# A change to a kernel

A Trainium2 kernel in raw Bass. Each change is traced through the code before it is run; then its result is given, and at the end why.

## The inputs

From the reference program:

~~~python
D_MODEL = 1024
BATCH = 1
SEQ = 256
DEPTH = 2
MIX_WIDTH = D_MODEL
POOL_WIDTH = MIX_WIDTH // 2
POOL_WINDOWS = (2, 4, 8, 16)
N_POOL_GROUPS = len(POOL_WINDOWS)
POOL_GROUP = POOL_WIDTH // N_POOL_GROUPS
ATTN_WIDTH = MIX_WIDTH - POOL_WIDTH
HEAD_DIM = 64
N_HEADS = ATTN_WIDTH // HEAD_DIM
N_KV_HEADS = 2
GQA_GROUP = N_HEADS // N_KV_HEADS
WINDOW = 128
BLOCK = 128
Q_OFF = POOL_WIDTH
K_OFF = Q_OFF + N_HEADS * HEAD_DIM
V_OFF = K_OFF + N_KV_HEADS * HEAD_DIM
IN_WIDTH = V_OFF + N_KV_HEADS * HEAD_DIM
N_KEYS = 128
N_EXPERTS = N_KEYS * N_KEYS
PEER_HEADS = 8
PEER_TOPK = 16
D_KEY = 256
D_HALF = D_KEY // 2
PEER_CHUNK = 128
RMS_EPS = 1e-6
N_MOD = 6
FOX_HEADS = 8
FOX_HEAD_DIM = 64
FOX_WIDTH = FOX_HEADS * FOX_HEAD_DIM
MLA_HEADS = 8
MLA_NOPE_DIM = 64
MLA_ROPE_DIM = 32
MLA_V_DIM = 64
MLA_WIDTH = MLA_HEADS * MLA_V_DIM
D_MIX = FOX_WIDTH + MLA_WIDTH
Q_LORA_RANK = 256
KV_LORA_RANK = 128
ROPE_THETA = 10000.0
Q_BLOCK = 128
N_GROUPS = 8
EXPERTS_PER_GROUP = 4
def setup_inputs(seed=0):
    out = dict(first_inputs(seed))
    for name, value in second_inputs(seed + 1).items():
        if name != "x":
            out[name + "_2"] = value
    return out
def setup_inputs(seed=0):
    import zlib
    import numpy as np
    out = dict(_drawn_inputs(seed))
    spreads = {}
    factors = {'q_norm_g': 3.276,
     'k_norm_g': 3.165,
     'q_norm_2': 5.29,
     'fox_out_norm_2': 2.86,
     'ffn_norm_2': 2.965,
     'final_norm_2': 2.823}
    for name, (base, spread) in spreads.items():
        noise = np.random.default_rng([zlib.crc32(name.encode()), seed]).standard_normal(out[name].shape)
        drawn = base * np.exp(spread * noise) if base else spread * noise
        out[name] = __import__('jax').numpy.asarray(drawn.astype(out[name].dtype))
    for name, factor in factors.items():
        out[name] = (out[name] * factor).astype(out[name].dtype)
    return out
~~~

## The kernel

This version passes the check below. Parts that the changes do not touch are left out, as marked.

~~~python
from contextlib import ExitStack
from math import pi
import concourse.bass as bass
from concourse import mybir
F32 = mybir.dt.float32
BF16 = mybir.dt.bfloat16
I32 = mybir.dt.int32
U32 = mybir.dt.uint32
ALU = mybir.AluOpType
ACT = mybir.ActivationFunctionType
AX = mybir.AxisListType.X
P = 128
D = 1024
KT = D // P
T = 256
TT = T // P
DEPTH = 2
EPS = 1e-6
MASKED = -1e30
LOWEST = -3.0e38
POOL = 512
WINDOWS = (2, 4, 8, 16)
HD = 64
NH = 8
NKV = 2
IN_A = 1280
NKEY = 128
NEXP = NKEY * NKEY
PH = 8
TOPK = 16
SLOTS = PH * TOPK
IN_B = 1960
REST = IN_B - 3 * 512
QL, KVL, ROPE = 256, 128, 32
DK = HD + ROPE
NG, EPG = 8, 4
NE = NG * EPG
DE = 256
CHUNK = 4096
NCHUNK = 4
RING = 4
EXP_F = 3 * KT * DE
EXP_RING = 4
BT = 64
NB = NE
NX = 8
NBX = NB + NX
NQ = 4
HQ = PH // NQ
NBANK = 6
def psum_jobs():
    jobs, order, count = {}, [], {"v": 0, "s": 0}
    def add(name, who):
        jobs[name] = (len(order), len(order) % NBANK, who, count[who])
        order.append(name)
        count[who] += 1
# ... lines 57 to 59 left out
        for tt in range(TT):
# ... lines 61 to 67 left out
        for tt in range(TT):
            add(("mix", l, tt), "v")
        for tt in range(TT):
# ... lines 71 to 73 left out
        for tt in range(TT):
# ... lines 75 to 80 left out
        for tt in range(TT):
# ... lines 82 to 89 left out
        for tt in range(TT):
# ... lines 91 to 95 left out
        for tt in range(TT):
# ... lines 97 to 100 left out
        for tt in range(TT):
            add(("fv", l, tt), "s")
        for tt in range(TT):
            add(("rest", l, tt), "v")
        for tt in range(TT):
            add(("cT", l, tt), "s")
        for tt in range(TT):
# ... lines 108 to 117 left out
        for tt in range(TT):
# ... lines 119 to 123 left out
        for tt in range(TT):
            for half in range(2):
                add(("fhT", l, tt, half), "s")
        for tt in range(TT):
# ... lines 128 to 130 left out
def attention_jobs(add, kind, l):
    for tt in range(TT):
        for b in range(2 * (tt + 1)):
            add((kind + "sc", l, tt, b), "v")
    for tt in range(TT):
        for b in range(2 * (tt + 1)):
            add((kind + "pT", l, tt, b), "s")
        add((kind + "pv", l, tt), "v")
def first_head(b, per):
    return b // 2 * 2 * per + b % 2
MIXER_CHUNKS = ("in0 ada ada in1 ada in2 ada ada ada out0 out1 ada ada ada wq0 ada wq1 ada ada wq2 wq3").split()
def weight_chunks():
    chunks, order, count = {}, [], {"v": 0, "p": 0}
    def add(name, who):
        chunks[name] = (len(order), len(order) % NCHUNK, who, count[who])
        order.append(name)
        count[who] += 1
# ... lines 148 to 168 left out
):
    J, JORDER = psum_jobs()
    CH, CORDER = weight_chunks()
    with ExitStack() as ctx:
        def sb(name, n, dt=F32):
            return ctx.enter_context(nc.sbuf_tensor(name, [P, n], dt))
        def sem(name):
            return ctx.enter_context(nc.semaphore(name))
# ... lines 177 to 179 left out
        X = sb("X", TT * D)[:].rearrange("p (t d) -> p t d", t=TT)
        HR = sb("HR", TT * D)[:].rearrange("p (t d) -> p t d", t=TT)
        HTF = sb("HT", KT * T)[:]
        HT = HTF.rearrange("p (k t) -> p k t", k=KT)
        HTB = HTF[:, 0:KT * 2 * BT].rearrange("p (k t) -> p k t", k=KT)
        JKT = sb("JK", 512)
        JUNK = JKT[:].bitcast(BF16)
        TMP = JKT[:]
        IDENT = sb("IDENT", P)[:]
        ONES = sb("ONES", P)[:]
        IDX = sb("IDX", TT * SLOTS, I32)[:].rearrange("p (t s) -> p t s", t=TT)
        GATE = sb("GATE", TT * SLOTS)[:].rearrange("p (t s) -> p t s", t=TT)
        SSQ = sb("SSQ", 32)[:]
        RT = sb("RT", 32)[:]
        RS = sb("RS", 32)[:]
        SV = sb("SV", 6 * 16)[:].rearrange("p (a t h) -> p a t h", a=6, t=TT)
        MX, NM, DEN, RD, SE, EXS = (SV[:, i] for i in range(6))
        SINK = sb("SINK", NH)[:]
        COND = sb("COND", KT)[:]
        EPST = sb("EPST", 1)[:]
        IOTA = sb("IOTA", TOPK)[:]
        COS = sb("COS", TT * 16)[:].rearrange("p (t f) -> p t f", t=TT)
        SIN = sb("SIN", TT * 16)[:].rearrange("p (t f) -> p t f", t=TT)
        STAGE = sb("STAGE", RING, I32)[:]
        DOT = sb("DOT", RING)[:]
        ACTV = sb("ACTV", RING)[:]
        SLOT = sb("SLOT", 2 * BT)[:]
        PLAN = sb("PLAN", 16, I32)[:]
        RW = sb("RW", 64)[:]
        def view(buf, at, pattern, **kw):
            n = 1
            for v in kw.pop("shape"):
                n *= v
            return buf[:, at:at + n].rearrange(pattern, **kw)
        G0 = NCHUNK * CHUNK
        ring = [arena[:, s * CHUNK:(s + 1) * CHUNK] for s in range(NCHUNK)]
        def g3(at, a, b, buf=arena, base=G0):
            return buf[:, base + at:base + at + a * b].rearrange("p (a b) -> p a b", a=a)
        NGAIN = g3(0, 2, D)
        ZEROS = arena[:, G0 + 4096:G0 + 4096 + NX * BT // P * D]
        PROJ = g3(0, TT, IN_A)
        KD = arena[:, G0 + 2560:G0 + 3072].rearrange("p (t k u d) -> p t k u d", t=TT, k=NKV, u=2)
        QT = g3(3072, 4, T)
        KTA = g3(4096, NKV, T)
        S_A = [g3(4608, NH, P), g3(5632, NH, T)]
        PT_A = arena[:, G0 + 7680:G0 + 9728].rearrange("p (k h q) -> p k h q", k=2, h=NH)
        POOLT = g3(7680, 4, T)
        QSQ = arena[:, G0 + 5632:G0 + 6912]
        MIXG = arena[:, G0 + 10240:G0 + 11264]
        PSC = arena[:, G0 + 11264:G0 + 11776]
        SUBK = g3(11776, 2, NKEY)
        SUBT = g3(6144, 2, NKEY)
        QTP = g3(0, 16, T)
        SS = [g3(4096, 16, NKEY), g3(8704, 16, NKEY)]
        OH = arena[:, G0 + 10752:G0 + 11264].rearrange("p (h k c) -> p h k c", h=HQ, k=TOPK)
        CAND = g3(11264, HQ, 256)
# ... lines 236 to 238 left out
        GU = g3(0, RING, D)
        GV = g3(4096, RING, D)
        DIAG = g3(8192, RING, P)
        MODL = [mod[:, l * 6144:(l + 1) * 6144] for l in range(DEPTH)]
        def mrow(l, i):
            return MODL[l][:, i * D:(i + 1) * D]
        BIAS = small[:, 0:2048].rearrange("p (h s) -> p h s", h=NH)
        MT = small[:, 2048:3584].rearrange("p (g t) -> p g t", g=4)
        POOLW = small[:, 3584:4096].rearrange("p (g d) -> p g d", g=4)
        QKG = small[:, 4096:4224]
        UQ = small[:, 0:1536].rearrange("p (k n) -> p k n", k=2)
        UKV = small[:, 1536:2560]
        FN = small[:, 2560:3584]
        ON = mod[:, 0:1024]
        FINAL = mod[:, 1024:2048]
        QG = mod[:, 2048:2304]
        KG = mod[:, 2304:2432]
        BFB = mod[:, 2432:2440]
        GR = mod[:, 2440:2760].rearrange("p (k n) -> p k n", k=KT)
        FQT = g3(2760, 4, T, mod, 0)
        FKT = g3(3784, 4, T, mod, 0)
        FV = g3(4808, TT, 512, mod, 0)
        R = g3(5832, TT, REST, mod, 0)
        CT = g3(6680, 3, T, mod, 0)
        QM = mod[:, 7448:8984].rearrange("p (t h d) -> p t h d", t=TT, h=NH)
        KM = mod[:, 8984:10520].rearrange("p (t h d) -> p t h d", t=TT, h=NH)
        UTRI = g3(10520, TT, T, mod, 0)
        CMASK = mod[:, 11032:11288]
        RTMP = mod[:, 11288:12288]
        YO = g3(7448, 2, D // 2, mod, 0)
        GUO = g3(8472, 2, DE, mod, 0)
        SG = mod[:, 10264:10520].rearrange("p (b j t) -> p b j t", b=2, j=2)
        HH = mod[:, 8984:9240].rearrange("p (b j t) -> p b j t", b=2, j=2)
        SEL = mod[:, 9240:9752].rearrange("p (b t s) -> p b t s", b=2, t=TT)
        EQ = mod[:, 9752:10264].rearrange("p (t k s) -> p t k s", t=TT, k=2)
        YG = g3(8192, 2 * TT, D)
        ENUM = RW[:, 16:48]
        GK = RW[:, 4:8].rearrange("p (t k) -> p t k", t=TT)
        DREL = RW[:, 8:12].rearrange("p (t k) -> p t k", t=TT)
        DESTI = RW[:, 12:16].bitcast(I32)
        KV = arena[:, G0:G0 + 2048].rearrange("p (t h d) -> p t h d", t=TT, h=NH)
        QMT = g3(2048, NH, T)
        LFB = arena[:, G0 + 2048:G0 + 4096].rearrange("p (t h q) -> p t h q", t=TT, h=NH)
        KMT = g3(4096, NH, T)
        S_B = [g3(6144, NH, P), g3(7168, NH, T)]
        PT_B = arena[:, G0 + 9216:G0 + 11264].rearrange("p (k h q) -> p k h q", k=2, h=NH)
        SQB = arena[:, G0 + 7168:G0 + 9216]
        AN = mod[:, 2760:3784]
        ONEHOT = RTMP[:, 500:628].rearrange("p (k t e) -> p k t e", k=2, t=TT)
        PICKS = RTMP[:, 630:694].rearrange("p (t e) -> p t e", t=TT)
        EXP = [arena[:, at:at + EXP_F] for at in (0, 2 * CHUNK, 2 * CHUNK + EXP_F, 2 * CHUNK + 2 * EXP_F)]
        WG = [slot[:, 0:2048].rearrange("p (k f) -> p k f", k=KT) for slot in EXP]
        WU = [slot[:, 2048:4096].rearrange("p (k f) -> p k f", k=KT) for slot in EXP]
        WD = [slot[:, 4096:6144].rearrange("p (j d) -> p j d", j=2) for slot in EXP]
        PS = ctx.enter_context(nc.psum_tensor("PS", [P, 8, 512], F32))
        PO = PS[:, NBANK:NBANK + 2, :]
        psum_ready = sem("psum_ready")
        evac = {"v": sem("evac_by_vector"), "s": sem("evac_by_scalar")}
        vector_step = sem("vector_step")
        scalar_step = sem("scalar_step")
        pool_step = sem("pool_step")
# ... lines 300 to 305 left out
        consts_ready = sem("consts_ready")
# ... lines 307 to 312 left out
        root_ready = sem("root_ready")
        rows_ready = sem("rows_ready")
# ... lines 315 to 361 left out
        def bank(name):
            return PS[:, J[name][1], :]
        def arrived(eng, name):
            eng.wait_ge(psum_ready, J[name][0] + 1)
        def taken(eng, name):
            eng.wait_ge(evac[J[name][2]], J[name][3] + 1)
        def loaded(eng, name):
            n, slot = CH[name][:2]
            eng.wait_ge(chunk_loaded[slot], 16 * (n // NCHUNK + 1))
        def row(ap, n):
            return ap.partition_broadcast(n)
        def if_extra(eng, l, extra, none):
            eng.wait_ge(plan_ready, 2 * l + 1)
            n = eng.value_load(PLAN[0:1, NX:NX + 1], min_val=0, max_val=NX)
            with eng.If(n > 0):
                extra()
            with eng.Else():
                none()
        def blocks(eng, l, body, flush, extra_counts):
            def run(first, count):
                for s in range(EXP_RING):
                    body(first, s, s)
                if count > 2:
                    with eng.Fori(first + 1, first + count) as i:
                        for s in range(EXP_RING):
                            body(i, s, EXP_RING)
                else:
                    for s in range(EXP_RING):
                        body(first + 1, s, EXP_RING)
                flush(first + count - 1, EXP_RING - 1)
            def none():
                for which, each in extra_counts:
                    eng.wait_ge(which, each * (l * NBX + NB))
                    eng.sem_inc(which, each * NX)
            run(0, NB // EXP_RING)
            if_extra(eng, l, lambda: run(NB // EXP_RING, NX // EXP_RING), none)
        def before(i, s, n):
            return (i, s - n) if s >= n else (i - 1, s - n + EXP_RING)
        Y = nc.dram_tensor("expert_rows", [NBX * BT, D], F32, kind="Internal").ap()
# ... lines 401 to 403 left out
            def source(name):
                kind, l, c = name[:3]
                if kind == "ada":
                    return w_ada[l, name[3] * 256:(name[3] + 1) * 256, c * 2048:(c + 1) * 2048]
                w = {"in": w_in, "out": w_out, "wq": peer_wq, "bin": w_in_2, "bout": w_o_2}[kind]
                return w[l, :, c * 512:min((c + 1) * 512, w.shape[2])]
# ... lines 410 to 430 left out
                    def expert(e, s):
                        sp.dma_start(EXP[s][:, 0:2048], wg[bass.ds(e, 1)][0]).then_inc(expert_loaded[s], 16)
                        sp.dma_start(EXP[s][:, 2048:4096], wu[bass.ds(e, 1)][0]).then_inc(expert_loaded[s], 16)
                        sp.dma_start(WD[s], wd[bass.ds(e, 1)][0]).then_inc(expert_loaded[s], 16)
# ... lines 435 to 445 left out
                    def extra():
                        for x in range(NX):
                            e = sp.value_load(PLAN[0:1, x:x + 1], min_val=0, max_val=NE - 1)
                            sp.wait_ge(down_done, l * NBX + NB + x - EXP_RING + 1)
                            expert(e + l * NE, x % EXP_RING)
                    def none():
                        for s in range(EXP_RING):
                            sp.wait_ge(expert_loaded[s], 48 * (l * NBX + NB) // EXP_RING)
                            sp.sem_inc(expert_loaded[s], 48 * NX // EXP_RING)
# ... lines 455 to 459 left out
        def _(pool):
            steps = [0]
            def go(ins):
                steps[0] += 1
                ins.then_inc(pool_step, 1)
            def sync():
                pool.wait_ge(pool_step, steps[0])
            def params(src_dst):
                for dst, src in src_dst:
                    pool.dma_start(dst, src).then_inc(params_loaded, 16)
            go(pool.memset(MODL[0][:, 0:3072], 0.0))
            sync()
            pool.wait_ge(acc_zeroed, 1)
            pool.dma_start(MODL[0][0:1, :], b_ada[0:1, :]).then_inc(bada_loaded, 16)
            go(pool.memset(mod[:, 6144:DEPTH * 6144], 0.0))
            go(pool.memset(ZEROS, 0.0))
            sync()
            pool.wait_ge(bada_loaded, 16)
            for l in range(1, DEPTH):
                pool.dma_start(MODL[l][0:1, :], b_ada[l:l + 1, :]).then_inc(bada_loaded, 16)
            pool.dma_start(NGAIN[:, 0], row(norm1_g[0], P)).then_inc(gains_loaded, 16)
            pool.dma_start(NGAIN[:, 1], row(norm2_g[0], P)).then_inc(gains_loaded, 16)
            pool.dma_start(Y[NB * BT:NBX * BT].rearrange("(p r) d -> p (r d)", p=P), ZEROS).then_inc(rows_cleared, 16)
            go(pool.memset(IDENT, 0.0))
# ... lines 484 to 524 left out
            def params_of_b(l):
                with nc.allow_non_contiguous_dma(reason="small parameter vectors"):
                    params([
                        (AN, row(attn_norm_2[l], P)), (FN, row(ffn_norm_2[l], P)),
                        (BFB, row(b_f_2[l], P)), (QG, row(q_norm_2[l], P)), (KG, row(kv_norm_2[l], P)),
                        (ON[:, 0:512], row(fox_out_norm_2[l], P)), (ON[:, 512:1024], row(mla_out_norm_2[l], P)),
                        (UQ, w_uq_2[l].rearrange("(k p) n -> p k n", p=P)), (UKV, w_ukv_2[l]),
                        (GR[:, :, 0:NG], w_group_2[l].rearrange("(p k) n -> p k n", k=KT)),
                        (GR[:, :, NG:NG + NE], w_router_2[l].rearrange("(p k) n -> p k n", k=KT)),
                    ])
            for l in range(DEPTH):
# ... lines 536 to 544 left out
                for tt in range(TT):
                    pool.wait_ge(idx_ready, NQ * (l * TT + tt + 1))
                    arrived(pool, ("s", l, TT - 1, NQ - 1))
                    if tt == 0 and l + 1 < DEPTH:
                        pool.dma_start(HTF[:, 0:D], row(norm1_g[l + 1], P)).then_inc(gains_loaded, 16)
                        pool.dma_start(HTF[:, D:2 * D], row(norm2_g[l + 1], P)).then_inc(gains_loaded, 16)
                    base = (l * TT + tt) * SLOTS
                    def gather(i, s):
                        pool.wait_ge(u_loaded[s], i * 16 + (base // RING) * 16) if (base or not isinstance(i, int)) else None
                        pool.wait_ge(v_loaded[s], i * 16 + (base // RING) * 16) if (base or not isinstance(i, int)) else None
                        pool.wait_ge(dot_ready, i * RING + (base + s + 1))
                        pool.wait_ge(expert_added, i * RING + (base + s + 1))
                        pool.tensor_copy(STAGE[:, s:s + 1], IDX[:, tt, bass.ds(i * RING + s, 1)]).then_inc(staged, 1)
                        pool.wait_ge(staged, i * RING + (base + s + 1))
                        pool.sem_inc(stage_seen, 1)
                        off = bass.IndirectOffsetOnAxis(ap=STAGE[:, s:s + 1], axis=0)
                        pool.indirect_dma_start(out=GU[:, s, :], out_offset=None, in_=u_rows, in_offset=off).then_inc(u_loaded[s], 16)
                        pool.indirect_dma_start(out=GV[:, s, :], out_offset=None, in_=v_rows, in_offset=off).then_inc(v_loaded[s], 16)
# ... lines 563 to 570 left out
            for l in range(DEPTH):
                if l == 0:
                    pool.wait_ge(layer_done, DEPTH)
                    go(pool.memset(UTRI, 1.0))
                    go(pool.memset(CMASK, 0.0))
                    go(pool.iota(SLOT, [[1, 2 * BT]], base=0, channel_multiplier=0, allow_small_or_imprecise_dtypes=True))
                    go(pool.iota(ENUM, [[1, NE]], base=0, channel_multiplier=0, allow_small_or_imprecise_dtypes=True))
                    go(pool.iota(RW[:, 48:56], [[1, 8]], base=0, channel_multiplier=0, allow_small_or_imprecise_dtypes=True))
                    sync()
                    go(pool.affine_select(out=UTRI, in_=UTRI, compare_op=ALU.is_ge, fill=0.0, base=0,
# ... lines 581 to 583 left out
                    sync()
                    pool.sem_inc(consts_ready, 1)
                def store(i, s, done):
                    b = i * EXP_RING + s
                    pool.wait_ge(y_out, b + l * NBX + 1)
                    pool.sem_inc(y_seen, 1)
                    for c in range(2):
                        pool.dma_start(Y[bass.ds(b * BT, BT), c * 512:(c + 1) * 512],
                                       YO[c * BT:(c + 1) * BT, s % 2]).then_inc(done[s % 2], 16)
                def extra():
                    for b in range(NX):
                        store((NB + b) // EXP_RING, b % EXP_RING, extra_stored[l])
                    for k in range(2):
                        pool.wait_ge(extra_stored[l][k], 32 * NX // 2)
# ... lines 598 to 611 left out
        def _(act):
# ... lines 613 to 615 left out
            def go(ins):
                steps[0] += 1
                ins.then_inc(scalar_step, 1)
            def sync():
                act.wait_ge(scalar_step, steps[0])
            def copy_out(name, dst, src):
                arrived(act, name)
                act.activation(dst, src, ACT.Copy).then_inc(evac["s"], 1)
            def root(parts, of_x=False):
                roots[0] += 1
                act.wait_ge(squares_ready, roots[0])
                if of_x:
                    for tt in range(TT):
                        go(act.activation(JUNK, X[:, tt], ACT.Square, accum_out=SSQ[:, tt:tt + 1]))
                        sync()
                for a, b, n in parts:
                    last = act.activation(RT[:, a:b], SSQ[:, a:b], ACT.Sqrt, bias=EPST, scale=1.0 / n)
                    if b != parts[-1][1]:
                        go(last)
                        sync()
                last.then_inc(root_ready, 1)
            def exps(S, sink):
                for tt in range(TT):
                    maxes[0] += 1
                    act.wait_ge(negmax_ready, maxes[0])
                    for h in range(NH):
                        act.activation(S[tt][:, h, :], S[tt][:, h, :], ACT.Exp, bias=NM[:, tt, h:h + 1],
                                       accum_out=DEN[:, tt, h:h + 1]).then_inc(probs_ready, 1)
                    if sink:
                        act.activation(EXS[:, tt], SE[:, tt], ACT.Exp).then_inc(probs_ready, 1)
            def transposed_probs(kind, l, PTX):
                for tt in range(TT):
                    for b in range(2 * (tt + 1)):
                        kt, h = divmod(4 * b, NH)
                        copy_out((kind + "pT", l, tt, b), PTX[:, kt, h:h + 4, :],
                                 bank((kind + "pT", l, tt, b)).rearrange("p (h q) -> p h q", h=4))
            def rows_transposed(kind, l):
                for tt in range(TT):
                    for half in range(2):
                        copy_out((kind, l, tt, half), HT[:, 4 * half:4 * half + 4, tt * P:(tt + 1) * P],
                                 bank((kind, l, tt, half)).rearrange("p (k t) -> p k t", k=4))
            act.wait_ge(cond_loaded, 16)
            act.activation(COND, COND, ACT.Silu).then_inc(cond_ready, 1)
            for n, table in enumerate((SIN, COS)):
                act.wait_ge(trig_in, n + 1)
                act.activation(table, table, ACT.Sin).then_inc(trig_out, 1)
            for n in range(12):
                if J[("ada", 0, n)][2] == "s":
                    copy_out(("ada", 0, n), MODL[0][:, n * 512:(n + 1) * 512], bank(("ada", 0, n)))
            for l in range(DEPTH):
                root([(0, TT, D)], of_x=True)
                rows_transposed("hT", l)
                for c in range(3):
                    n = min(512, IN_A - c * 512)
                    for tt in range(TT):
                        copy_out(("in", l, c, tt), PROJ[:, tt, c * 512:c * 512 + n], bank(("in", l, c, tt))[:, 0:n])
                for b in range(2):
                    copy_out(("pool", l, b), POOLT[:, 2 * b:2 * b + 2, :],
                             bank(("pool", l, b)).rearrange("p (g t) -> p g t", g=2))
                root([(0, 20, HD)])
                for tt in range(TT):
                    copy_out(("qT", l, tt), QT[:, :, tt * P:(tt + 1) * P],
                             bank(("qT", l, tt)).rearrange("p (k t) -> p k t", k=4))
                copy_out(("kT", l), KTA, bank(("kT", l)).rearrange("p (k t) -> p k t", k=NKV))
                exps(S_A, True)
                transposed_probs("a", l, PT_A)
                root([(0, 4, 512)])
                rows_transposed("yT", l)
                copy_out(("subT", l), SUBT, bank(("subT", l))[:, 0:256].rearrange("p (k t) -> p k t", k=2))
                root([(0, TT, D)], of_x=True)
                rows_transposed("h2T", l)
                def scores_out(c):
                    for tt in range(TT):
                        copy_out(("s", l, tt, c), SS[tt][:, 4 * c:4 * c + 4, :],
                                 bank(("s", l, tt, c)).rearrange("p (g t) -> p g t", g=4))
# ... lines 691 to 696 left out
                if l + 1 < DEPTH:
                    for n in range(12):
                        copy_out(("ada", l + 1, n), MODL[l + 1][:, n * 512:(n + 1) * 512], bank(("ada", l + 1, n)))
                for tt in range(TT):
                    base = (l * TT + tt) * SLOTS
                    act.wait_ge(gexp_in, l * TT + tt + 1)
                    act.activation(GATE[:, tt], GATE[:, tt], ACT.Exp).then_inc(gexp_out, 1)
                    with act.Fori(0, SLOTS // RING) as i:
                        for s in range(RING):
                            act.wait_ge(dot_ready, i * RING + (base + s + 1 + RING))
                            act.activation(ACTV[:, s:s + 1], DOT[:, s:s + 1], ACT.Gelu).then_inc(gelu_ready, 1)
            for l in range(DEPTH):
                root([(0, TT, D)], of_x=True)
                rows_transposed("bhT", l)
                for b in range(4):
# ... lines 712 to 714 left out
                for tt in range(TT):
                    copy_out(("fv", l, tt), FV[:, tt], bank(("fv", l, tt)))
                act.wait_ge(logsig_in, l + 1)
                z = RTMP[:, 16:32]
                go(act.activation(z, z, ACT.Exp, scale=-1.0))
                sync()
                act.activation(z, z, ACT.Ln, bias=ONES[:, 0:1]).then_inc(logsig_out, 1)
                root([(0, 2, QL), (2, 4, KVL)])
                for tt in range(TT):
                    copy_out(("cT", l, tt), CT[:, :, tt * P:(tt + 1) * P],
# ... lines 725 to 741 left out
                transposed_probs("m", l, PT_B)
                root([(0, 32, HD)])
                rows_transposed("byT", l)
                root([(0, TT, D)], of_x=True)
                rows_transposed("fhT", l)
                for n in range(2):
                    act.wait_ge(router_in, 2 * l + n + 1)
                    z = RTMP[:, 100:116] if n == 0 else RTMP[:, 200:202]
                    act.activation(z, z, ACT.Exp).then_inc(router_out, 1)
                def silu(i, s):
                    b = i * EXP_RING + (l * NBX + s)
                    act.wait_ge(turned, b + 1)
                    gates = PS[:, 6 + s % 2, 0:2 * P].rearrange("p (j t) -> p j t", j=2)[:, :, 0:BT]
                    act.activation(SG[:, s % 2], gates, ACT.Silu).then_inc(silu_done, 1)
                def body(i, s, n):
                    if n:
                        silu(*before(i, s, 1))
                    if s % 2 == 0:
                        for c in range(2):
                            act.wait_ge(picked, i * EXP_RING + (l * NBX + s + c + 1))
                            act.activation(HTB[:, c * 4:(c + 1) * 4].rearrange("p k t -> p (k t)"), PS[:, c, :],
                                           ACT.Copy).then_inc(picked_out, 1)
                blocks(act, l, body, silu, [(picked_out, 1), (silu_done, 1)])
            root([(0, TT, D)], of_x=True)
        @block.tensor
        def _(pe):
            rows = [0]
            probs = [0]
            def begin(name):
                n = J[name][0]
                if n >= NBANK:
                    taken(pe, JORDER[n - NBANK])
            def transpose_rows(kind, l):
                rows[0] += 1
                for tt in range(TT):
                    pe.wait_ge(rows_ready, 4 * (rows[0] - 1) + 2 * (tt + 1))
                    for half in range(2):
                        begin((kind, l, tt, half))
                        for k in range(4):
                            kk = 4 * half + k
                            last = pe.transpose(bank((kind, l, tt, half))[:, k * P:(k + 1) * P],
                                                HR[:, tt, kk * P:(kk + 1) * P], IDENT)
                        last.then_inc(psum_ready, 1)
            def project(job, l, wname, c, n, order=range(TT)):
                loaded(pe, (wname, l, c))
                w = ring[CH[(wname, l, c)][1]][:, 0:KT * n].rearrange("p (k n) -> p k n", k=KT)
                for tt in order:
                    name = job(tt)
                    begin(name)
                    for k in range(KT):
                        last = pe.matmul(bank(name)[:, 0:n], HT[:, k, tt * P:(tt + 1) * P], w[:, k, :],
                                         start=(k == 0), stop=(k == KT - 1))
                    last.then_inc(psum_ready, 1)
            def release():
                pe.sem_inc(chunk_used["p"], 1)
            def weights_first(name, l, wname, c, cols, first, final):
                if first:
                    loaded(pe, (wname, l, c))
                w = ring[CH[(wname, l, c)][1]][:, :].rearrange("p (k n) -> p k n", k=KT)
                begin(name)
                for j in range(2):
                    at = cols + j * P
                    for k in range(KT):
                        last = pe.matmul(bank(name)[:, j * T:(j + 1) * T], w[:, k, at:at + P], HT[:, k, :],
                                         start=(k == 0), stop=(k == KT - 1))
                last.then_inc(psum_ready, 1)
# ... lines 808 to 836 left out
            pe.sem_inc(expert_added, RING)
            pe.wait_ge(consts_ready, 1)
            def modulation(l):
                pe.wait_ge(acc_ready, l + 1)
                for n in range(12):
                    begin(("ada", l, n))
                    pe.matmul(bank(("ada", l, n)), ONES, MODL[l][:, n * 512:(n + 1) * 512],
                              start=True, stop=True).then_inc(psum_ready, 1)
            modulation(0)
            for l in range(DEPTH):
# ... lines 847 to 885 left out
                def score(to, h, tt, nk):
                    at = HD * (h % 2)
                    return pe.matmul(to, QT[at:at + HD, h // 2, tt * P:(tt + 1) * P],
                                     KTA[at:at + HD, h // (NH // NKV), 0:nk], start=True, stop=True)
# ... lines 890 to 903 left out
                def key_scores(c):
                    taken(pe, ("wq", l, 2 * c + 1))
                    for tt in range(TT):
                        begin(("s", l, tt, c))
                        for j in range(4):
                            hp = 4 * c + j
                            last = pe.matmul(bank(("s", l, tt, c))[:, j * P:(j + 1) * P],
                                             QTP[:, hp, tt * P:(tt + 1) * P], SUBT[:, hp % 2, :],
                                             start=True, stop=True)
                        last.then_inc(psum_ready, 1)
# ... lines 914 to 925 left out
                    def add(i, s, first=False):
                        pe.wait_ge(v_loaded[s], i * 16 + (base // RING + 1) * 16)
                        pe.wait_ge(diag_ready, i * RING + (base + s + 1))
                        for half in range(2):
                            last = pe.matmul(PO[:, half, :], DIAG[:, s, :], GV[:, s, half * 512:(half + 1) * 512],
                                             start=first, stop=False, skip_group_check=True)
                        last.then_inc(expert_added, 1)
# ... lines 933 to 939 left out
            for l in range(DEPTH):
# ... lines 941 to 960 left out
                for tt in range(TT):
# ... lines 962 to 969 left out
                    for c in range(2):
                        begin(("ukv", l, tt, c))
                        pe.matmul(bank(("ukv", l, tt, c)), CT[:, 2, tt * P:(tt + 1) * P],
                                  UKV[:, 512 * c:512 * c + 512], start=True, stop=True).then_inc(psum_ready, 1)
                pe.wait_ge(decay_ready, l + 1)
                if l == 0:
                    pe.wait_ge(consts_ready, 2)
                def fox_score(to, h, tt, nk):
                    at = HD * (h % 2)
                    pe.matmul(to, FQT[at:at + HD, h // 2, tt * P:(tt + 1) * P], FKT[at:at + HD, h // 2, 0:nk],
                              start=True, stop=False)
                    for k in range(tt + 1):
                        last = pe.matmul(to, LFB[:, k, h, :], UTRI[:, k, 0:nk], start=False, stop=(k == tt))
                    return last
# ... lines 984 to 994 left out
                def mla_score(to, h, tt, nk):
                    return pe.matmul(to, QMT[0:DK, h, tt * P:(tt + 1) * P], KMT[0:DK, h, 0:nk], start=True, stop=True)
# ... lines 997 to 1021 left out
                def down(i, s):
                    b = i * EXP_RING + (l * NBX + s)
                    pe.wait_ge(hidden_ready, b + 1)
                    if l or s > 1 or not isinstance(i, int) or i:
                        pe.wait_ge(y_out, b - 1)
                    for j in range(2):
                        for c in range(2):
                            last = pe.matmul(PS[c * BT:(c + 1) * BT, 4 + s % 2, :], HH[:, s % 2, j, :],
                                             WD[s][:, j, c * 512:(c + 1) * 512], start=(j == 0), stop=(j == 1))
                    last.then_inc(down_done, 1)
                def turn(i, s):
                    b = i * EXP_RING + (l * NBX + s)
                    pe.wait_ge(gate_up_out, b + 1)
                    for j in range(2):
                        last = pe.transpose(PS[:, 6 + s % 2, j * P:(j + 1) * P], GUO[:, s % 2, j * P:(j + 1) * P], IDENT)
                    last.then_inc(turned, 1)
                def body(i, s, n):
# ... lines 1039 to 1051 left out
                    if isinstance(i, int):
                        pe.wait_ge(expert_loaded[s], (l * NBX // EXP_RING + i + 1) * 48)
                    else:
                        pe.wait_ge(expert_loaded[s], i * 48 + (l * NBX // EXP_RING + 1) * 48)
                    for k in range(KT):
# ... lines 1057 to 1062 left out
                def flush(i, s):
                    down(*before(i, s, 1))
                    turn(i, s)
                    down(i, s)
                blocks(pe, l, body, flush, [(picked, 1), (gate_up_done, 1), (turned, 1), (down_done, 1)])
        @block.vector
        def _(dve):
# ... lines 1070 to 1073 left out
            def go(ins):
                steps[0] += 1
                ins.then_inc(vector_step, 1)
            def sync():
                dve.wait_ge(vector_step, steps[0])
            def step(ins):
                go(ins)
                sync()
            def root(n):
                dve.sem_inc(squares_ready, 1)
                roots[0] += 1
                dve.wait_ge(root_ready, roots[0])
                step(dve.reciprocal(RS[:, 0:n], RT[:, 0:n]))
            def attention_rows(kind, l, S, scale, bias, sink):
                for tt in range(TT):
                    nk = (tt + 1) * P
                    per = 512 // nk
                    for b in range(NH // per):
                        name = (kind + "sc", l, tt, b)
                        arrived(dve, name)
                        heads = slice(first_head(b, per), first_head(b, per) + 2 * per - 1, 2)
                        dve.scalar_tensor_tensor(S[tt][:, heads, :],
                                                 bank(name).rearrange("p (h s) -> p h s", h=per), scale,
                                                 bias(tt, heads, per, nk), ALU.mult, ALU.add).then_inc(evac["v"], 1)
                    taken(dve, name)
                    step(dve.tensor_reduce(MX[:, tt], S[tt], AX, ALU.max))
                    if sink:
# ... lines 1101 to 1105 left out
            def attention_values(kind, l, at, sink):
                for tt in range(TT):
                    probs[0] += NH + sink
                    dve.wait_ge(probs_ready, probs[0])
                    if sink:
                        step(dve.tensor_tensor(DEN[:, tt], DEN[:, tt], EXS[:, tt], ALU.add))
                    step(dve.reciprocal(RD[:, tt], DEN[:, tt]))
                    arrived(dve, (kind + "pv", l, tt))
                    dve.tensor_tensor(HR[:, tt, at:at + 512].rearrange("p (h d) -> p h d", h=NH),
                                      bank((kind + "pv", l, tt)).rearrange("p (h d) -> p h d", h=NH),
                                      RD[:, tt, :].unsqueeze(2).broadcast_to([P, NH, HD]), ALU.mult).then_inc(evac["v"], 1)
            dve.sem_inc(dot_ready, RING)
            FREQ, ANG, TURN = TMP[:, 0:16], TMP[:, 32:64], TMP[:, 64:96]
            POS = RW[:, 2:4]
            dve.memset(MODL[0][:, 3072:6144], 0.0).then_inc(acc_zeroed, 1)
            for k in range(16):
                go(dve.memset(FREQ[:, k:k + 1], 10000.0 ** (-k / 16.0)))
# ... lines 1123 to 1135 left out
                step(dve.scalar_tensor_tensor(tab, TURN, -C2, tab, ALU.mult, ALU.add))
                step(dve.scalar_tensor_tensor(tab, TURN, -C3, tab, ALU.mult, ALU.add))
                step(dve.tensor_scalar(tab, tab, quarter, 3.1415925, ALU.add, ALU.min))
                step(dve.tensor_scalar(tab, tab, -3.1415925, None, ALU.max))
                dve.sem_inc(trig_in, 1)
            dve.wait_ge(cond_ready, 1)
            def accumulate(l, first, count):
                if first == 0:
                    dve.wait_ge(bada_loaded, 16 * (l + 1))
                for n in range(first, first + count):
                    c3, kp = divmod(n, 4)
                    name = ("ada", l, c3, kp)
                    loaded(dve, name)
                    w = ring[CH[name][1]].rearrange("p (k n) -> p k n", k=2)
                    acc = MODL[l][:, c3 * 2048:(c3 + 1) * 2048]
                    for k in range(2):
                        step(dve.scalar_tensor_tensor(acc, w[:, k, :], COND[:, 2 * kp + k:2 * kp + k + 1], acc,
                                                      ALU.mult, ALU.add))
                    dve.sem_inc(chunk_used["v"], 1)
                if n == 11:
                    dve.sem_inc(acc_ready, 1)
            def accumulate_next(l, first, count):
                if l + 1 < DEPTH:
                    accumulate(l + 1, first, count)
            accumulate(0, 0, 12)
            dve.wait_ge(gains_loaded, 32)
            for n in range(12):
                name = ("ada", 0, n)
                if J[name][2] == "v":
                    arrived(dve, name)
                    gain = NGAIN[:, n // 2 == 4, (n % 2) * 512:(n % 2 + 1) * 512]
                    dve.scalar_tensor_tensor(MODL[0][:, n * 512:(n + 1) * 512], bank(name), 1.0, gain,
                                             ALU.add, ALU.mult).then_inc(evac["v"], 1)
            def modulated(l, i):
                for tt in range(TT):
                    step(dve.scalar_tensor_tensor(HR[:, tt], X[:, tt], RS[:, tt:tt + 1], mrow(l, i + 1), ALU.mult, ALU.mult))
                    dve.tensor_tensor(HR[:, tt], HR[:, tt], mrow(l, i), ALU.add).then_inc(rows_ready, 2)
            dve.wait_ge(x_loaded, 16)
            for l in range(DEPTH):
                root(TT)
                taken(dve, ("ada", l, 11))
                taken(dve, ("ada", l, 9))
                if l:
                    dve.wait_ge(gains_loaded, 16 * 2 * (l + 1))
                    for n, i in enumerate((1, 4)):
                        step(dve.scalar_tensor_tensor(mrow(l, i), mrow(l, i), 1.0, HTF[:, n * D:(n + 1) * D], ALU.add, ALU.mult))
                modulated(l, 0)
                accumulate_next(l, 0, 4)
                dve.wait_ge(params_loaded, 16 * 7 * (l + 1))
                taken(dve, ("in", l, 2, 1))
                qk = PROJ[:, :, POOL:POOL + 640]
                sq = QSQ.rearrange("p (t n) -> p t n", t=TT)
                step(dve.tensor_tensor(sq, qk, qk, ALU.mult))
                step(dve.tensor_reduce(SSQ[:, 0:20], QSQ.rearrange("p (h d) -> p h d", d=HD), AX, ALU.add))
                root(20)
                heads = qk.rearrange("p t (h d) -> p t h d", d=HD)
                rs = RS[:, 0:20].rearrange("p (t h) -> p t h", t=TT)
                step(dve.tensor_tensor(heads, heads, rs.unsqueeze(3).broadcast_to([P, TT, 10, HD]), ALU.mult))
                for tt in range(TT):
                    q = heads[:, tt, 0:NH]
                    ins = dve.tensor_tensor(q, q, QKG[:, 0:HD].unsqueeze(1).broadcast_to([P, NH, HD]), ALU.mult)
                    if tt == 0:
                        step(ins)
                    else:
                        ins.then_inc(qk_ready, 1)
                for u in range(2):
                    for tt in range(TT):
                        ins = dve.tensor_tensor(KD[:, tt, :, u, :], heads[:, tt, NH:NH + NKV],
                                                QKG[:, HD:2 * HD].unsqueeze(1).broadcast_to([P, NKV, HD]), ALU.mult)
                        if tt == 0:
                            step(ins)
                        else:
                            ins.then_inc(qk_ready, 1)
                for tt in range(TT):
                    arrived(dve, ("mix", l, tt))
                    dve.tensor_tensor(HR[:, tt, 0:512], bank(("mix", l, tt)), PSC, ALU.mult).then_inc(evac["v"], 1)
                attention_rows("a", l, S_A, HD ** -0.5,
                               lambda tt, heads, per, nk: BIAS[:, heads, 2 * P - nk:2 * P], True)
                attention_values("a", l, 512, 1)
                taken(dve, ("apv", l, 1))
                for tt in range(TT):
                    for half in range(2):
                        y = HR[:, tt, half * 512:(half + 1) * 512]
                        n = 2 * tt + half
                        step(dve.tensor_tensor_reduce(JUNK[:, 0:512], y, y, 1.0, 0.0, ALU.mult, ALU.add, SSQ[:, n:n + 1]))
                root(4)
                for tt in range(TT):
                    for half in range(2):
# ... lines 1224 to 1228 left out
                for c in range(2):
                    for tt in range(TT):
                        name = ("out", l, c, tt)
                        arrived(dve, name)
                        part = slice(c * 512, (c + 1) * 512)
                        dve.tensor_tensor(TMP, bank(name), mrow(l, 2)[:, part], ALU.mult).then_inc(evac["v"], 1)
                        taken(dve, name)
                        step(dve.tensor_tensor(X[:, tt, part], X[:, tt, part], TMP, ALU.add))
                        if 2 * c + tt < 3:
                            accumulate_next(l, 6 + 2 * c + tt, 1)
                root(TT)
                modulated(l, 3)
                accumulate_next(l, 9, 3)
# ... lines 1242 to 1260 left out
                def best_of_halves(tt, c):
                    taken(dve, ("s", l, tt, c))
                    best16(2 * HQ, SS[tt][:, 2 * HQ * c:2 * HQ * (c + 1)], V16, I16)
                    step(dve.tensor_copy(F16, I16))
                def best_of_sums(tt, c):
                    step(dve.tensor_tensor(CAND.rearrange("p h (i j) -> p h i j", i=TOPK),
                                           v2[:, :, 0, :].unsqueeze(3).broadcast_to(wide),
                                           v2[:, :, 1, :].unsqueeze(2).broadcast_to(wide), ALU.add))
                    best16(HQ, CAND, BV, BI)
# ... lines 1270 to 1292 left out
                    def dot(i, s):
                        dve.wait_ge(u_loaded[s], i * 16 + (base // RING + 1) * 16)
                        dve.wait_ge(dot_ready, i * RING + (base + s + RING))
                        dve.tensor_tensor_reduce(JUNK, GU[:, s, :], HR[:, tt], 1.0, 0.0, ALU.mult, ALU.add,
                                                 DOT[:, s:s + 1]).then_inc(dot_ready, 1)
                    def diag(i, s):
                        dve.wait_ge(gelu_ready, i * RING + (base + s + 1))
                        dve.wait_ge(expert_added, i * RING + (base + s + 1))
                        dve.tensor_scalar(DIAG[:, s, :], IDENT, ACTV[:, s:s + 1], GATE[:, tt, bass.ds(i * RING + s, 1)],
                                          ALU.mult, ALU.mult).then_inc(diag_ready, 1)
# ... lines 1303 to 1331 left out
                dve.sem_inc(layer_done, 1)
            def gained(gain, inc):
                for tt in range(TT):
                    dve.scalar_tensor_tensor(HR[:, tt], X[:, tt], RS[:, tt:tt + 1], gain, ALU.mult,
                                             ALU.mult).then_inc(inc, 2 if inc is rows_ready else 1)
            pb = 16 * 7 * DEPTH + 16
            for l in range(DEPTH):
# ... lines 1339 to 1366 left out
                if l == 0:
                    dve.wait_ge(trig_out, 2)
                    dve.wait_ge(consts_ready, 2)
                kr = R[:, :, 8 + QL + KVL:REST]
                kt = [RTMP[:, 300 + 32 * i:332 + 32 * i].rearrange("p (t f) -> p t f", t=TT) for i in range(4)]
# ... lines 1372 to 1396 left out
                def causal(tt, heads, per, nk):
                    return CMASK[:, 2 * P - nk:2 * P].unsqueeze(1).broadcast_to([P, per, nk])
# ... lines 1399 to 1424 left out
                GL = RTMP[:, 0:80].rearrange("p (t n) -> p t n", t=TT)
# ... lines 1426 to 1518 left out
                def y_rows(i, s):
                    b = i * EXP_RING + (l * NBX + s)
                    dve.wait_ge(down_done, b + 1)
                    if not isinstance(i, int):
                        dve.wait_ge(y_stored[s % 2], i * 64 + 32 * (l * NB // 2 + s // 2))
                    elif EXP_RING * i + s - 2 < NB:
                        if l or i or s > 1:
                            dve.wait_ge(y_stored[s % 2], 32 * (l * NB // 2 + i * 2 + s // 2))
                    else:
                        dve.wait_ge(extra_stored[l][s % 2], 32 * ((EXP_RING * i + s - NB) // 2))
                    dve.tensor_copy(YO[:, s % 2], PS[:, 4 + s % 2, :]).then_inc(y_out, 1)
                def hidden(i, s):
                    b = i * EXP_RING + (l * NBX + s)
                    dve.wait_ge(silu_done, b + 1)
                    ups = PS[:, 6 + s % 2, 0:2 * P].rearrange("p (j t) -> p j t", j=2)[:, :, BT:P]
                    dve.tensor_tensor(HH[:, s % 2], SG[:, s % 2], ups, ALU.mult).then_inc(hidden_ready, 1)
# ... lines 1535 to 1550 left out
                def flush(i, s):
                    y_rows(*before(i, s, 1))
                    hidden(i, s)
                    y_rows(i, s)
# ... lines 1555 to 1562 left out
_INS = ["x", "c", "w_ada", "b_ada", "norm1_g", "norm2_g", "w_in", "pool_w", "pool_scale", "q_norm_g", "k_norm_g",
# ... lines 1564 to 1567 left out
_OUTS = [((1, 256, 1024), "float32")]
def kernel(**inputs):
# ... lines 1570 to 1575 left out
    for name in _INS:
        a = _np.ascontiguousarray(inputs[name])
        arrays[f"in_{name}_dram"] = a
        args.append(nc.dram_tensor(f"in_{name}_dram", a.shape, _mybir.dt.from_np(a.dtype), kind="ExternalInput").ap())
    for i, (shape, dtype) in enumerate(_OUTS):
        dt = _mybir.dt.from_np(_np.dtype(dtype))
        args.append(nc.dram_tensor(f"out_{i}_dram", shape, dt, kind="ExternalOutput").ap())
# ... lines 1583 to 1587 left out
~~~

## The check

Each version is built for the chip and then run in the instruction-level simulator with its race detector on. The run must end, and the outputs must be finite and agree with the reference within bounds. A version can fail by a data race, a semaphore race, a deadlock, NaN or inf, wrong values, a read of memory that it has not written, or a refusal by the build. The simulator fills memory that was never written with NaN and refuses most reads of bytes that still belong to an earlier tile. The race detector takes semaphore waits and drains, with what follows from them, as order. Queue order serves between TensorE's matmuls and transposes, except in the row-tile case below; on another engine it does not order a compute instruction's write after an earlier compute instruction's read, whatever the distance. It also counts as data races, when nothing orders them, two engines on one PSUM bank and 32-partition quadrant, reads included; two matmuls from different row tiles of one tiling mode into one bank and quadrant; and two Pool instructions in which different Q7 cores both read or both write the same 16 partitions, the cores being counted from each operand's start partition. A wait on an engine's compute instruction covers its earlier compute instructions. Most reads of SBUF or PSUM bytes last written under another tensor's name are refused, padding included.

## Change 1, to the kernel above

~~~diff
--- before.py
+++ after.py
@@ -659,11 +659,13 @@
             for n, table in enumerate((SIN, COS)):
                 act.wait_ge(trig_in, n + 1)
                 act.activation(table, table, ACT.Sin).then_inc(trig_out, 1)
+            root([(0, TT, D)], of_x=True)
             for n in range(12):
                 if J[("ada", 0, n)][2] == "s":
                     copy_out(("ada", 0, n), MODL[0][:, n * 512:(n + 1) * 512], bank(("ada", 0, n)))
             for l in range(DEPTH):
-                root([(0, TT, D)], of_x=True)
+                if l:
+                    root([(0, TT, D)], of_x=True)
                 rows_transposed("hT", l)
                 for c in range(3):
                     n = min(512, IN_A - c * 512)
@@ -1157,29 +1159,35 @@
             def accumulate_next(l, first, count):
                 if l + 1 < DEPTH:
                     accumulate(l + 1, first, count)
+            def gain_rows(which):
+                for n in which:
+                    arrived(dve, ("ada", 0, n))
+                    gain = NGAIN[:, n // 2 == 4, (n % 2) * 512:(n % 2 + 1) * 512]
+                    dve.scalar_tensor_tensor(MODL[0][:, n * 512:(n + 1) * 512], bank(("ada", 0, n)), 1.0, gain,
+                                             ALU.add, ALU.mult).then_inc(evac["v"], 1)
+            def modulated(l, i):
+                for tt in range(TT):
+                    step(dve.scalar_tensor_tensor(HR[:, tt], X[:, tt], RS[:, tt:tt + 1], mrow(l, i + 1), ALU.mult, ALU.mult))
+                    dve.tensor_tensor(HR[:, tt], HR[:, tt], mrow(l, i), ALU.add).then_inc(rows_ready, 2)
             accumulate(0, 0, 12)
             dve.wait_ge(gains_loaded, 32)
-            for n in range(12):
-                name = ("ada", 0, n)
-                if J[name][2] == "v":
-                    arrived(dve, name)
-                    gain = NGAIN[:, n // 2 == 4, (n % 2) * 512:(n % 2 + 1) * 512]
-                    dve.scalar_tensor_tensor(MODL[0][:, n * 512:(n + 1) * 512], bank(name), 1.0, gain,
-                                             ALU.add, ALU.mult).then_inc(evac["v"], 1)
-            def modulated(l, i):
-                for tt in range(TT):
-                    step(dve.scalar_tensor_tensor(HR[:, tt], X[:, tt], RS[:, tt:tt + 1], mrow(l, i + 1), ALU.mult, ALU.mult))
-                    dve.tensor_tensor(HR[:, tt], HR[:, tt], mrow(l, i), ALU.add).then_inc(rows_ready, 2)
             dve.wait_ge(x_loaded, 16)
             for l in range(DEPTH):
                 root(TT)
-                taken(dve, ("ada", l, 11))
-                taken(dve, ("ada", l, 9))
-                if l:
+                if l == 0:
+                    gain_rows((2, 3))
+                    taken(dve, ("ada", 0, 1))
+                    taken(dve, ("ada", 0, 3))
+                else:
+                    taken(dve, ("ada", l, 11))
                     dve.wait_ge(gains_loaded, 16 * 2 * (l + 1))
                     for n, i in enumerate((1, 4)):
                         step(dve.scalar_tensor_tensor(mrow(l, i), mrow(l, i), 1.0, HTF[:, n * D:(n + 1) * D], ALU.add, ALU.mult))
                 modulated(l, 0)
+                if l == 0:
+                    gain_rows((8, 9))
+                    taken(dve, ("ada", 0, 9))
+                    taken(dve, ("ada", 0, 11))
                 accumulate_next(l, 0, 4)
                 dve.wait_ge(params_loaded, 16 * 7 * (l + 1))
                 taken(dve, ("in", l, 2, 1))
~~~

### Trace

1. Hunks in order.
 - ACT: `root([(0, TT, D)], of_x=True)` moves ahead of the layer-0 modulation copies, and the loop's call becomes `if l:`. It touches X, JUNK, SSQ, RT, EPST, `squares_ready` and `root_ready`.
 - DVE: the gain loop becomes `gain_rows(which)`, and `modulated` moves up unchanged.
 - DVE layer loop, l=0: `gain_rows((2, 3))`, waits on ada 1 and 3, `modulated`, `gain_rows((8, 9))`, waits on ada 9 and 11. For l=1 the wait on ada 9 goes.
 - These touch PS banks, NGAIN, MODL[0], `evac` and `rows_ready`.

2. Which jobs does `gain_rows` have to cover? The old loop took every n with `J[name][2] == "v"`; the lines of psum_jobs that assign it are partly left out. The gain test `n // 2 == 4` picks norm2 for 8 and 9. The l=1 code adds 1 and multiplies by the gain for rows i = 1 and 4, which are columns 1024:2048 and 4096:5120, so n = 2, 3, 8, 9. The "v" jobs are thus 2, 3, 8, 9, and ACT copies 0, 1, 4, 5, 6, 7, 10, 11. DVE still evacuates in job order, so the counts stay 0, 1, 2, 3 among "v".

3. Can the root exchange deadlock? DVE runs `accumulate(0, 0, 12)`, which increments `acc_ready`, then waits for `gains_loaded` 32 and `x_loaded` 16, then root adds 1 to `squares_ready`. None of these needs an ACT copy; `cond_ready` and the Sin work precede ACT's root. ACT meets `squares_ready` ≥ 1, squares both X tiles with a sync after each, and increments `root_ready`. DVE goes on with `root_ready` ≥ 1. Meanwhile PE fills jobs 0 to 5 in banks 0 to 5 and stops at `begin` of job 6, which waits for job 0.

4. Does the bank ring then move?
 - ACT copies job 0 and job 1, freeing jobs 6 and 7. DVE takes 2 and 3, giving `evac["v"]` = 2, which frees 8 and 9. ACT copies 4 and 5, freeing 10 and 11.
 - DVE's wait on ada 1 asks `evac["s"]` ≥ 2 and the wait on ada 3 asks `evac["v"]` ≥ 2; both are reachable without `modulated`.
 - PE issues 6 to 11 and then the hT transposes as jobs 12 to 15. Jobs 12 and 13 need jobs 6 and 7 from ACT; jobs 14 and 15 need 8 and 9, which DVE takes after `modulated`.
 - DVE never waits for hT before those, so no cycle forms. `taken` of 11 needs the eighth ACT copy, which needs only jobs 0 to 11.

5. Does `modulated(0, 0)` read finished rows? mrow(0, 0) is n = 0 and 1, covered by `evac["s"]` ≥ 2. mrow(0, 1) is n = 2 and 3, covered by `evac["v"]` ≥ 2. RS comes from `step(dve.reciprocal(...))`. HR has no earlier reader at l=0. The explicit waits matter because VectorE queue order does not make a same-engine read-after-write safe, as the Trainium skill's VectorE page says.

6. The later `gain_rows((8, 9))` keeps NGAIN alive longer. NGAIN is G0..G0+2048, and PROJ is G0..G0+2560 in the same arena. ACT's copy of ("in", 0, 0, 1) writes G0+1280..G0+1792, inside norm2's half at G0+1024..G0+2048. Can it overtake DVE's read?
 - That copy needs `arrived` on an "in" job, numbered above 15, so PE has run job 15 first. Job 15 (hT, bank 3) began with `taken(pe, JORDER[9])`, that is `evac["v"]` ≥ 4, the completion of gain 9, which covers gain 8.
 - The chain DVE gain 9, PE job 15, `psum_ready`, ACT copy orders the overwrite. Norm1's half is read earlier still.
 - Numbering: `modulation(0)` stands before PE's layer loop and `psum_ready` counts PE's order, so ada holds 0 to 11. The hT block is TT times 2 halves, four jobs.

7. PSUM conflicts: DVE reads banks 2 and 3, ACT banks 0, 1, 4, 5. PE writes bank 2 again only after the matching `taken`. Different banks do not collide. MODL[0] columns of n are PE's moving operand for matmul n, and `arrived` comes before the write over them. Columns 4096:5120 written by gain 8 and 9 are not among those `modulated(0, 0)` reads.

8. Later readers of MODL[0]: mrow 2 to 5 are n = 4 to 11. The waits on ada 9 (`evac["v"]` ≥ 4) and 11 (`evac["s"]` ≥ 8) precede `accumulate_next`, hence every such read. For l=1, ACT copies all twelve with `evac["s"]`, so the wait on 11 covers 9 and the dropped line loses nothing.

9. What did ACT's root gain from standing after the copies? `bias=EPST` in the Sqrt reads a constant. In the old order ACT had met `arrived` on ada 0, and PE had passed `pe.wait_ge(consts_ready, 1)`, so Pool's constants were ordered before it. Now no `arrived` precedes.
 - The remaining ordered sources are DVE's `trig_in` and `squares_ready`. Of the printed DVE waits, `bada_loaded` and `gains_loaded` belong to DMAs that Pool issues before the IDENT memset, so they prove nothing about later constants.
 - The lines that write EPST and DVE's lines 1123 to 1135 are left out. `POS = RW[:, 2:4]` is read for the angles there, and no printed DVE line writes it; a per-partition position may be an iota job, which the Trainium skill gives to GPSIMD. If that holds here, DVE must therefore wait for Pool in those lines. Whether that wait is on `consts_ready` is not shown, so this point remains open rather than a finding.

10. JUNK shares bytes with TMP, where FREQ, ANG and TURN live. Their last visible reads are in `step` calls that end before `trig_in`, and ACT waits for both `trig_in` values and for `squares_ready`. The next TMP writer on DVE comes after `root_ready`. SSQ and RT have no earlier user.

11. Root counts: ACT calls root once before the loop and skips l=0, so the sequence against DVE's roots is unchanged. `gain_rows` keeps the legal form, one PSUM input and one SBUF input into SBUF. The new names are defined before use.

12. Weighing: the ring order, NGAIN's longer life and the row waits all close. The riskiest new access that closes is gain 9's read of NGAIN against the PROJ copy, held by `taken(pe, JORDER[n - NBANK])`. The one open exposure is the order of EPST before ACT's earlier Sqrt, which would be a data race or an unwritten read if DVE's omitted wait does not cover it. The forecast is a pass, with that reservation.

Verdict before the run: it passes the check (chance of passing: 75 in 100).

### Result

The version failed with a data race.

~~~text
RaceCondition: Single-core race (core 0)
READ(EPST) without proper synchronization with prior op WRITE(EPST) which is Pool instruction #15, but this READ is only synchronized with Pool instructions through #8.
Prior Instruction I-650 :  PL Memset out=[dt.float32@EPST_set:[[1, 128], [1, 1]]] mode=Const constant=897988541  update:S[pool_step]++1
Current Instruction I-1651 : ACT Activation wait:S[scalar_step]>=2 out=[dt.float32@RT_set:[[32, 128], [1, 2]]] in=[dt.float32@SSQ_set:[[32, 128], [1, 2]], dt.float32@EPST_set:[[1, 128], [1, 1]], 0.0009765625, 0] func=ActivationFunctionType.Sqrt  update:S[root_ready]++1
~~~

## Trying a fix

Step 9 found this: ACT's I-1651, the Sqrt with `bias=EPST` in the moved `root`, is ordered only through Pool #8, but the memset I-650 is Pool #15. A wait on `consts_ready` before that call restores what `arrived` on ada 0 supplied through PE.

~~~diff
--- before.py
+++ after.py
@@ -660,4 +660,5 @@
                 act.wait_ge(trig_in, n + 1)
                 act.activation(table, table, ACT.Sin).then_inc(trig_out, 1)
+            act.wait_ge(consts_ready, 1)
             root([(0, TT, D)], of_x=True)
             for n in range(12):
~~~

PE's `consts_ready` wait was the order that ACT inherited in the passing version, so the same count should cover the EPST memset. The second increment comes later from Pool, so it leaves this wait sound. ACT needed that signal before its first copy anyway, so a deadlock is unlikely. The remaining risk is a second race in the moved gains or squares that the first one hid; steps 4 to 8 and 10 speak against it. Chance of passing: 90 in 100.

The patched version passed the check.

The pass confirms that count 1 of `consts_ready` covers the EPST memset, though the increment itself is in left-out lines. The check found no second fault behind it; the patched version was not run on a chip. The wait cures the fault and keeps the earlier root. It also holds back the two Square calls, which do not read EPST: a possible overlap with Pool's constants is given up. No printed line needs the same repair.

## Why change 1 failed

The deciding rule is in the check's description, and the Trainium skill's architecture page agrees: engines run in parallel and synchronize only through semaphores. Before the change, PE's `consts_ready` wait ahead of `modulation(0)` protected these lines.

A chip has the same unordered pair. The memset likely lands long before `accumulate(0, 0, 12)` ends, but nothing enforces it; a stale EPST would give a wrong bias (not run).

The trace in hindsight. Step 9 reached the right place. Its inference from `POS = RW[:, 2:4]` that DVE "must therefore wait for Pool" was a guess, and with those lines left out the point was rightly called open.

The error was to let that possible wait count towards a pass: a wait for the POS producer need cover Pool only as far as that producer, and EPST may be written later. The message shows that whatever order ACT had from Pool stopped short of it.

The only visible route from `consts_ready` to ACT's root was through PE, and the hunk placed the root ahead of it. Step 12 still put the forecast at a pass, with this exposure as a reservation. The pass of the patched version bears out the counts in steps 4 to 6, which also hold on recount.

To carry over. When an instruction is hoisted on its engine, list every operand, constants such as a bias tile included, and for each that another engine writes find a wait that still stands before it and covers that operand's own writer, directly or through another engine's waits; a wait on an earlier instruction of the writing engine does not.
